# A change to a kernel

A Trainium2 kernel in raw Bass. Each change is traced through the code before it is run; then its result is given, and at the end why.

## The inputs

From the reference program:

~~~python
D_MODEL = 1024
BATCH = 1
SEQ = 1024
DEPTH = 1
MIX_WIDTH = D_MODEL
HG_HEADS = 4
HG_DK = 128
HG_DV = 128
HG_KEY_WIDTH = HG_HEADS * HG_DK
HG_VAL_WIDTH = HG_HEADS * HG_DV
HG_CHUNK = 64
ATT_HEADS = 8
ATT_KV_HEADS = 2
ATT_GROUP = ATT_HEADS // ATT_KV_HEADS
ATT_HD = 64
ATT_Q_WIDTH = ATT_HEADS * ATT_HD
ATT_KV_WIDTH = ATT_KV_HEADS * ATT_HD
WINDOW = 128
ATT_BLOCK = 128
HG_COLS = 2 * HG_KEY_WIDTH + 2 * HG_VAL_WIDTH
ATT_COLS = ATT_Q_WIDTH + 2 * ATT_KV_WIDTH
IN_COLS = HG_COLS + ATT_COLS
D_FF = 2816
CONV_W = 3
EPS = 1e-6
POOL_WINDOWS = (2, 4, 8, 16)
N_POOL_GROUPS = len(POOL_WINDOWS)
POOL_GROUP_DIM = D_MODEL // 8
POOL_W = N_POOL_GROUPS * POOL_GROUP_DIM
FOX_HEADS = 8
FOX_HEAD_DIM = 64
FOX_W = FOX_HEADS * FOX_HEAD_DIM
Q_BLOCK = 128
OFF_POOL = 0
OFF_Q = OFF_POOL + POOL_W
OFF_K = OFF_Q + FOX_W
OFF_V = OFF_K + FOX_W
OFF_F = OFF_V + FOX_W
OFF_GP = OFF_F + FOX_HEADS
OFF_GF = OFF_GP + D_MODEL
IN_W = OFF_GF + D_MODEL
N_MEM = 256
X_HEADS = 4
def setup_inputs(seed=0):
    out = dict(first_inputs(seed))
    for name, value in second_inputs(seed + 1).items():
        if name != "x":
            out[name + "_2"] = value
    return out
def setup_inputs(seed=0):
    import zlib
    import numpy as np
    out = dict(_drawn_inputs(seed))
    spreads = {}
    factors = {'b_attn': 3.208,
     'hg_norm_w': 4.715,
     'sinks': 8.0,
     'norm_ffn_w': 3.562,
     'conv_b': 4.933,
     'conv_b_2': 8.0}
    for name, (base, spread) in spreads.items():
        noise = np.random.default_rng([zlib.crc32(name.encode()), seed]).standard_normal(out[name].shape)
        drawn = base * np.exp(spread * noise) if base else spread * noise
        out[name] = __import__('jax').numpy.asarray(drawn.astype(out[name].dtype))
    for name, factor in factors.items():
        out[name] = (out[name] * factor).astype(out[name].dtype)
    return out
~~~

## The kernel

This version passes the check below. Parts that the changes do not touch are left out, as marked.

~~~python
from contextlib import ExitStack
import concourse.bass as bass
from concourse import mybir
F32 = mybir.dt.float32
F32R = mybir.dt.float32r
BF16 = mybir.dt.bfloat16
I32 = mybir.dt.int32
U8 = mybir.dt.uint8
ALU = mybir.AluOpType
ACT = mybir.ActivationFunctionType
AX = mybir.AxisListType
P = 128
# ... lines 13 to 15 left out
HALF = 512
# ... lines 17 to 23 left out
HG = 4
LEVELS = 7
# ... lines 26 to 87 left out
def program(nc, a, out):
# ... lines 89 to 102 left out
    with ExitStack() as ctx:
# ... lines 104 to 131 left out
        lvl = sb("lvl", [P, LEVELS, P], U8)
# ... lines 133 to 154 left out
        zq1 = dram("zq1", (HG * P, T))
        zf1 = dram("zf1", (HG * P, T))
        zg1 = dram("zg1", (HG * P, T))
# ... lines 158 to 582 left out
        class Join(Stage):
# ... lines 584 to 593 left out
            def tile(self, pe, n):
# ... lines 595 to 600 left out
                if n == 0:
                    pe.wait_ge(*first.lo(1))
                    pe.wait_ge(*first.o_lo(HG - 1))
# ... lines 604 to 1288 left out
                        pool.wait_ge(*self.product(2 * self.GROUPS - 2, 4))
                    elif n < 3:
                        pool.wait_ge(*self.product(2 * self.GROUPS - 1, 4 if slot else 3))
                    else:
                        pool.wait_ge(*self.chunk_done(n - 3))
                    for j in range(5):
                        if j < 4:
                            cols = slice(j * HALF, (j + 1) * HALF)
                            pool.tensor_copy(wh[slot][:, cols], raw[n % 2][:, cols]).then_inc(self.rows_hi.sem, 1)
                        if j:
                            cols = slice((j - 1) * HALF, j * HALF)
                            pool.wait_ge(*self.rows_hi(4 * n + j))
                            ins = pool.tensor_tensor(wl[slot][:, cols], raw[n % 2][:, cols], wh[slot][:, cols].bitcast(F32), ALU.subtract)
                    ins.then_inc(self.rows_ready.sem, 1)
                for c in range(2 * self.GROUPS):
                    units(c)
                for n in range(self.CHUNKS):
                    rows(n)
            def held(self):
                return {self.SLOTS[n % 3]: self.chunk_done(n) for n in range(self.CHUNKS - 3, self.CHUNKS)}
        class First(Stage):
            follows = True
            CHUNKS = (("v", 0, "in1_v_mk", 0), ("mk", 0, "in1_v_mk", 1), ("mk", 1, "mem", 0), ("mv", 0, "mem", 1), ("mv", 1, "mem_g", 0),
                      ("g", 0, "mem_g", 1), ("f", 1, "in1_fq2", 0), ("q", 1, "in1_fq2", 1), ("v", 1, "in1_vg2", 0), ("g", 1, "in1_vg2", 1),
                      ("a", 0, "in1_a_kv", 0), ("kv", 0, "in1_a_kv", 1), ("a", 1, "in1_a2", 0))
            AHEAD = 8
            STEPS = 9
            HEADS_AT = (9, 11, 13)
            def __init__(self, name, enter):
                self.enter = enter
                super().__init__(name)
            @staticmethod
            def parts(what):
                return 1 if what in ("mk", "mv") else 4
            @staticmethod
            def beside(h):
                return range(8) if h < HG - 1 else (0, 1, 2, 3, 5)
            def setup(self):
                c = counter
                n = sum(self.parts(what) for what, _, _, _ in self.CHUNKS)
                self.n = n
                self.h_full, self.h_done = c("project_full", 4), c("project_z_done", 4)
                self.q_full, self.q_done = c("projecttokens_full", n), c("projecttokens_free", n)
                self.zst = [c(f"project_z_stored{j}", 16 * uses) for j, uses in enumerate((2, 2, 11, 10))]
                release("in1_fq", 0, self.h_full, 2, 0)
                release("in1_fq", 1, self.h_full, 4, 0)
                at = 0
                for what, _, seg, pos in self.CHUNKS:
                    at += self.parts(what)
                    release(seg, pos, self.q_full, at, 0)
                self.m_full, self.m_hi, self.m_lo = c("half_acc1", KT), c("half_hi0", KT), c("half_lo0", KT)
                per_head = {"f_loaded": 16, "q_loaded": 16, "v_loaded": 16, "g_loaded": 16, "fk": 2, "scan": 8, "dd": 14, "ex": 7, "mr": 7, "pl": 8, "pr": 8, "e0": 2}
                def s(what):
                    return c("hgrn_" + what, HG * per_head.get(what, 1))
                self.f_loaded, self.q_loaded, self.v_loaded, self.g_loaded = s("f_loaded"), s("q_loaded"), s("v_loaded"), s("g_loaded")
                self.fk, self.lnf, self.scan = s("fk"), s("lnf"), s("scan")
                self.dd, self.ex, self.mr, self.pl, self.pr = s("dd"), s("ex"), s("mr"), s("pl"), s("pr")
                self.e0, self.q0, self.de, self.ke, self.ee = s("e0"), s("q0"), s("de"), s("ke"), s("ee")
                self.tk, self.kc, self.kv, self.st, self.oo = s("tk"), s("kc"), s("kv"), s("st"), s("oo")
                self.vt, self.vc = s("vt"), s("vc")
                self.sq, self.ss, self.l2, self.r2, self.n1, self.n2, self.hi, self.lo = (
                    s(x) for x in ("sq", "ss", "l2", "r2", "n1", "n2", "hi", "lo"))
                self.o_stored, self.o_loaded = s("o_stored"), s("o_loaded")
                def x(j):
                    return XTf[:, j * T:(j + 1) * T]
                self.q, self.v, self.b, self.k, self.KE, self.KET, self.o = (x(j) for j in range(7))
                self.v_odd = self.v.rearrange("p (c a n) -> p c a n", a=2, n=P)[:, :, 1, :]
                self.vt_bank = PS[:, 6, :].rearrange("p (c n) -> p c n", n=P)
                self.E = [x(7), sc(T, T)]
                self.M = [sc(5 * T, T), sc(2 * T, T)]
                self.ST, self.Q0, self.S = sc(0, T), sc(3 * T, T), sc(4 * T, T)
                self.F = self.E[1]
                self.R = self.S
                self.ends = sm[:, 0:NBLK]
                self.g, self.f = aHf[:, 0, :], aHf[:, 1, :]
                self.level = [PS[:, 4, :], PS[:, 5, :]]
                self.w_loaded = [c("attend_loaded0", 64), c("attend_loaded1", 64)]
                self.wV_turned, self.wV_ready, self.o_hi, self.o_lo = c("hgrn_wV_turned", 1), c("hgrn_wV_ready", 1), s("o_hi"), s("o_lo")
                self.s_full, self.m_ready, self.e_done = c("attend_s_full", 16), c("attend_m_ready", 16), c("attend_exp_done", 16)
                self.mx, self.inv, self.p_ready = c("attend_mx", 16), c("attend_inv", 32), c("attend_den", 32)
# ... lines 1369 to 1375 stand in the diff
                self.vz_done = self.q_done(36)
                self.wP = [self.E[1], self.M[1], self.ST]
                self.wPT = [[sc((3 + j) * T + i * HALF, HALF) for i in range(2)] for j in range(2)]
            def lower(self, l):
                return self.M[l % 2][:, 0:HALF]
            def upper(self, l):
                return self.M[l % 2][:, HALF:T]
            def first_tiles(self, pe):
                for h in range(2):
                    for pos in range(2):
                        if h == 0:
                            pe.wait_ge(w_ready[pos], use("in1_fq", pos, 0) + 2)
                        H, L = weights(pos, KT)
                        for k in range(KT):
                            if pos == 0:
                                pe.wait_ge(*self.enter.lo[h](max(k + 1, 4) if h else k + 1))
                            half_tiles(pe, H, L, (0, 1), k, KT, h, (4 * pos + h, 4 * pos + 2 + h), self.h_full if h else None)
                            if h == 0:
                                self.enter.between(pe, pos, k)
            def products(self, pe):
                n = 0
                for what, _, seg, pos in self.CHUNKS:
                    slot = segments[seg][1][pos][0]
                    pe.wait_ge(w_ready[slot], use(seg, pos, 0) + 2)
                    H, L = weights(slot, KT)
                    for part in range(self.parts(what)):
                        pe.wait_ge(*(self.q_done(n - 1) if n >= 2 else self.h_done(1)))
                        bank = PS[:, n % 2, :]
                        tokens, u = (), (UH, UL)
                        if what == "v":
                            tokens = (2 * part, 2 * part + 1)
                        elif what == "mv":
                            tokens, u = (0, 1), UM
                            pe.wait_ge(*self.m_lo(KT))
                        if what == "mk":
                            pe.wait_ge(*self.m_lo(KT))
                            for f in range(2):
                                for k in range(KT):
                                    for j, (w, x) in enumerate(((H, UM[0]), (H, UM[1]), (L, UM[0]))):
                                        mm = pe.matmul(bank[:, f * MEM:(f + 1) * MEM], w[:, k, f * P:(f + 1) * P], x[:, k, :],
                                                       start=(k == 0 and j == 0), stop=(k == KT - 1 and j == 2))
                        elif not tokens:
                            f, h = part // 2, part % 2
                            for k in range(KT):
                                for j, (w, x) in enumerate(((H, UH), (H, UL), (L, UH))):
                                    mm = pe.matmul(bank, w[:, k, f * P:(f + 1) * P], x[:, k, half(h)],
                                                   start=(k == 0 and j == 0), stop=(k == KT - 1 and j == 2))
                        for y, t in enumerate(tokens):
                            out = bank[:, y * CH:(y + 1) * CH]
                            for k in range(KT):
                                for j, (w, x) in enumerate(((H, u[0]), (L, u[0]), (H, u[1]))):
                                    mm = pe.matmul(out, x[:, k, t * P:(t + 1) * P], w[:, k, :],
                                                   start=(k == 0 and j == 0), stop=(k == KT - 1 and j == 2))
                        mm.then_inc(self.q_full.sem, 1)
                        n += 1
                        yield
            def memory_tiles(self, pe):
                pe.wait_ge(*self.enter.by_dve(6))
                for k in range(KT):
                    if k in (0, 2, 4):
                        pe.wait_ge(*self.h_done(k // 2 + 2))
                    if k >= 6:
                        pe.wait_ge(*self.m_lo(k - 5))
                    for b in range(2):
                        tr = pe.transpose(self.memory_tile(k)[:, b * P:(b + 1) * P], MN[:, b, k * P:(k + 1) * P], ident[:])
                    tr.then_inc(self.m_full.sem, 1)
            def memory_tile(self, k):
                return PS[:, 2 + k % 6, 0:MEM]
            def sums(self, pe, h):
                pe.wait_ge(*self.sq(h + 1))
                pe.wait_ge(*self.kc(h + 1))
                if h == HG - 1:
                    pe.wait_ge(*self.wV_ready(1))
                for x in range(2):
                    mm = pe.matmul(pair(1)[:, half(x)], ones[:], self.o[:, half(x)], start=True, stop=True)
                mm.then_inc(self.ss.sem, 1)
            def head_step(self, pe, h, p):
                def c(t, n):
                    return t[:, n * P:(n + 1) * P]
                if p == 0:
# ... lines 1456 to 1464 left out
                if 1 <= p <= LEVELS:
                    l = p - 1
                    pe.wait_ge(*self.mr(h * LEVELS + (l + 1)))
# ... lines 1468 to 1492 left out
                if p == 8:
                    pe.wait_ge(*self.pr(h * 8 + 8))
                    pe.wait_ge(*self.st(h * 7 + 7))
                    pe.wait_ge(*self.q0(h + 1))
# ... lines 1497 to 1506 left out
            def turn_values(self, pe):
                pe.wait_ge(*self.vz_done)
                pe.wait_ge(*self.kc(HG))
# ... lines 1510 to 1512 left out
            def window(self, pe, products):
                def scores(u):
# ... lines 1515 to 1518 left out
                    if u == 0:
                        pe.wait_ge(*self.pr(HG * 8))
# ... lines 1521 to 1526 left out
                    for i in range(4):
                        r, t = i // 2, i % 2
                        rows = slice(r * 64, (r + 1) * 64)
                        mm = pe.matmul(self.scores_at(u)[:, i * CH:i * CH + nk * P], self.wQ[2 * g + t][rows, b * P:(b + 1) * P],
                                       self.wK[g][rows, k0 * P:(k0 + nk) * P], start=True, stop=True)
                    mm.then_inc(self.s_full.sem, 1)
                def turn(u):
                    k0, nk = self.window_keys(u % 8)
                    pe.wait_ge(*self.p_ready(2 * u + 2))
                    pe.wait_ge(*(self.pt_done(u) if u >= 1 else self.l2(HG)))
# ... lines 1537 to 1540 left out
                def values(u):
# ... lines 1542 to 1546 left out
                    pe.wait_ge(*(self.wo_lo(u - 1) if u >= 2 else self.n1(HG)))
# ... lines 1548 to 1552 left out
                for t in range(16 + 3):
                    if t < 16:
                        scores(t)
                    if t == 0:
                        self.sums(pe, HG - 1)
# ... lines 1558 to 1565 left out
            def tensor(self, pe):
# ... lines 1567 to 1572 left out
                for h in range(HG):
                    for p in range(self.STEPS):
# ... lines 1575 to 1577 left out
                        if h == HG - 1 and p == 6:
                            self.turn_values(pe)
                self.window(pe, products)
            def scalar(self, act):
# ... lines 1582 to 1638 left out
                                    store(j, ak1[:, :], z, "k")
                                tile += 1
                            yield
                def load(dst, src, loaded, *names):
                    for name in names:
                        act.wait_ge(*stored[name])
                    act.dma_start(dst, src).then_inc(loaded.sem, 16)
                def load_rows(dst, src, h, loaded, what):
                    load(dst, src[h * P:(h + 1) * P, :], loaded, what + str(h))
                def load_values(h):
                    load(self.v.rearrange("p (c n) -> p c n", c=NBLK), v1.rearrange("(c p) n -> p c n", p=P)[:, :, h * P:(h + 1) * P],
                         self.v_loaded, f"v{h // 2}0", f"v{h // 2}1")
                def logarithm(h):
                    act.wait_ge(*self.fk(h * 2 + 1))
                    act.wait_ge(*(self.mr(h * LEVELS) if h else self.fk(2)))
                    act.activation(self.E[0], self.F if h else self.E[0], ACT.Ln).then_inc(self.lnf.sem, 1)
                evacuated = evacuations()
                for n in range(self.AHEAD):
                    if n == 1:
                        for k in range(KT):
                            act.wait_ge(*self.m_full(k + 1))
                            if k == 0:
                                act.wait_ge(*self.enter.stored[1](32))
                            act.activation(UM[0][:, k, :], self.memory_tile(k), ACT.Copy, scale=pc("mem_g_2", k)).then_inc(self.m_hi.sem, 1)
                    if n == 2:
                        load(self.KE, zf1[0:P, :], self.f_loaded, "f0")
                        load_rows(self.q, zq1, 0, self.q_loaded, "q")
                    if n == 4:
                        logarithm(0)
                    if n == 5:
                        for j in range(2):
                            act.wait_ge(*self.zst[j](uses[j]))
                        load_values(0)
                    next(evacuated)
                for j in range(2, 4):
                    act.wait_ge(*self.zst[j](uses[j]))
                def squares(h):
                    act.wait_ge(*self.oo(h + 1))
                    if h:
                        act.wait_ge(*self.o_stored(16 * h))
                    act.activation(self.o, pair(3), ACT.Square).then_inc(self.sq.sem, 1)
                def log_of_sums(h):
                    act.wait_ge(*self.ss(h + 1))
                    act.activation(self.R, pair(1), ACT.Ln, bias=eps, scale=1.0 / P).then_inc(self.l2.sem, 1)
                def root(h):
                    act.wait_ge(*self.l2(h + 1))
                    act.activation(self.R, self.R, ACT.Exp, scale=-0.5).then_inc(self.r2.sem, 1)
                def head_step(h, p):
                    def decay(l):
                        act.wait_ge(*self.dd(h * 14 + 2 * (l + 1)))
                        act.activation(self.E[l % 2], self.E[l % 2], ACT.Exp).then_inc(self.ex.sem, 1)
                    if p == 0:
                        if h:
                            squares(h - 1)
                            load_values(h)
                        decay(0)
                        act.wait_ge(*self.scan(h * 8 + 8))
                        act.activation(self.ends.rearrange("p (n t) -> p n t", t=1),
                                       self.b.rearrange("p (n t) -> p n t", n=NBLK)[:, :, P - 1:P], ACT.Exp).then_inc(self.e0.sem, 1)
                        act.activation(self.Q0, self.b, ACT.Exp).then_inc(self.e0.sem, 1)
                        act.wait_ge(*self.de(h + 1))
                        act.activation(self.KE, self.KE, ACT.Exp).then_inc(self.ee.sem, 1)
                    if p == 1:
                        decay(1)
                        if h + 1 < HG:
                            act.wait_ge(*self.fk(h * 2 + 2))
                            load_rows(self.f, zf1, h + 1, self.f_loaded, "f")
                    if p == 2:
                        if h:
                            log_of_sums(h - 1)
                            root(h - 1)
                        decay(2)
                    if p == 3:
                        decay(3)
                    if p == 4:
                        act.wait_ge(*self.tk(h + 1))
                        act.activation(self.KET, pair(1), ACT.Copy).then_inc(self.kc.sem, 1)
                        decay(4)
                    if p == 5:
                        if h:
# ... lines 1719 to 1724 stand in the diff
                    if p == 6:
                        decay(6)
                    if p == 7 and h + 1 < HG:
                        act.wait_ge(*self.mr(h * LEVELS + LEVELS))
                        act.wait_ge(*self.q0(h + 1))
                        load_rows(self.q, zq1, h + 1, self.q_loaded, "q")
                    if h == HG - 1:
                        if p == 6:
# ... lines 1733 to 1744 stand in the diff
                    load(self.wQ[t], aq1[t * P:(t + 1) * P, :], self.w_loaded[t // 2], f"a{t}")
                def load_keys(g):
                    for r in range(2):
                        load(self.wK[g][r * 64:(r + 1) * 64, :], ak1[g * 64:(g + 1) * 64, :], self.w_loaded[g], "k")
                for h in range(HG):
                    for p in range(self.STEPS):
                        head_step(h, p)
                        if p == 8 and h + 1 < HG:
                            logarithm(h + 1)
                        if p - 1 in self.beside(h):
                            next(evacuated)
                last = HG - 1
                squares(last)
                def probs(u):
                    nk = self.window_keys(u % 8)[1]
                    act.wait_ge(*self.m_ready(u + 1))
                    nm, den = self.columns(1, u), self.columns(3, u)
                    act.activation(self.columns(2, u), self.columns(2, u), ACT.Exp).then_inc(self.es.sem, 1)
                    for i in range(4):
                        x = self.wP[u % 3][:, i * CH:i * CH + nk * P]
                        e = act.activation(x, x, ACT.Exp, bias=nm[:, i:i + 1], scale=0.125, accum_out=den[:, i:i + 1])
                    e.then_inc(self.e_done.sem, 1)
                def turned(u):
                    n = self.window_keys(u % 8)[1] * HALF
                    act.wait_ge(*self.pt_full(u + 1))
                    if u == 1:
                        act.wait_ge(*self.n1(HG))
                    if u >= 2:
                        act.wait_ge(*self.wo_full(u - 1))
                    act.activation(sc((3 + u % 2) * T, n), pair(1)[:, 0:n], ACT.Copy).then_inc(self.pt_done.sem, 1)
                def high(u):
                    g, b = u // 8, u % 8
                    act.wait_ge(*self.wo_full(u + 1))
                    act.activation(UH[:, 4 + 2 * g:6 + 2 * g, b * P:(b + 1) * P], PS[:, 6 + u % 2, 0:CH].rearrange("p (t n) -> p t n", t=2),
                                   ACT.Copy).then_inc(self.wo_hi.sem, 1)
                for t in range(16 + 4):
                    if 0 <= t - 4 < 16:
                        high(t - 4)
                    if 0 <= t - 2 < 16:
                        turned(t - 2)
                    if t < 16:
                        probs(t)
                    if t in self.HEADS_AT:
                        h = self.HEADS_AT.index(t)
                        act.wait_ge(*self.o_loaded(16))
                        act.activation(UH[:, h, :], ULf[:, h, :], ACT.Copy).then_inc(self.o_hi.sem, 1)
                    if t == 1:
                        root(last)
                    if t == 4:
                        act.wait_ge(*self.n2(HG))
                        act.activation(UH[:, last, :], self.o, ACT.Copy).then_inc(self.hi.sem, 1)
                    if t == 0:
                        log_of_sums(last)
                    if t < self.SPREAD:
                        next(evacuated)
                    if t == self.SPREAD:
                        load_queries(2)
                        load_queries(3)
                        act.wait_ge(*self.o_stored(16 * last))
                        act.dma_start(ULf[:, 0:last, :], o1.rearrange("(k p) t -> p k t", p=P)).then_inc(self.o_loaded.sem, 16)
            def columns(self, what, u):
                return sm[:, what * 8 + (u % 2) * 4:what * 8 + (u % 2) * 4 + 4]
            def vector(self, dve):
                for k in range(KT):
                    dve.wait_ge(*self.m_hi(k + 1))
                    dve.scalar_tensor_tensor(out=UM[1][:, k, :], in0=self.memory_tile(k), scalar=pc("mem_g_2", k), in1=UM[0][:, k, :].bitcast(F32),
                                             op0=ALU.mult, op1=ALU.subtract).then_inc(self.m_lo.sem, 1)
                def halves(t, m):
                    v = t.rearrange("p (n h m) -> p n h m", h=2, m=m)
                    return v[:, :, 0, :], v[:, :, 1, :]
                def evens(t):
                    return t.rearrange("p (n t) -> p n t", n=NBLK)[:, 0::2, :]
                def odds(t):
                    return t.rearrange("p (n t) -> p n t", n=NBLK)[:, 1::2, :]
                def normed(h):
                    dve.wait_ge(*self.r2(h + 1))
                    dve.scalar_tensor_tensor(out=self.o, in0=pair(3), scalar=pc("hg_norm_w"), in1=self.R,
                                             op0=ALU.mult, op1=ALU.mult).then_inc(self.n1.sem, 1)
                def gated(h):
                    dve.wait_ge(*self.n1(h + 1))
                    dve.wait_ge(*self.g_loaded(h * 16 + 16))
                    dve.tensor_tensor(self.o, self.o, self.g, ALU.mult).then_inc(self.n2.sem, 1)
                def head_step(h, p):
                    def exponents(l):
# ... lines 1829 to 1832 left out
                        if l >= 2:
                            dve.wait_ge(*self.mr(h * LEVELS + (l - 1)))
                        dve.tensor_tensor(e0, ref, b0, ALU.subtract).then_inc(self.dd.sem, 1)
                        dve.tensor_tensor(e1, b1, ref, ALU.subtract).then_inc(self.dd.sem, 1)
                    def decayed(l):
# ... lines 1838 to 1842 left out
                        dve.wait_ge(*self.ex(h * LEVELS + (l + 1)))
# ... lines 1844 to 1847 left out
                        dve.tensor_tensor(self.upper(l).rearrange("p (n m) -> p n m", m=m), q1, e1, ALU.mult).then_inc(self.mr.sem, 1)
# ... lines 1849 to 1857 left out
                    if p == 0:
                        dve.wait_ge(*self.f_loaded(h * 16 + 16))
                        if h:
                            dve.wait_ge(*self.mr(h * LEVELS))
# ... lines 1862 to 1889 left out
                    if 1 <= p <= LEVELS:
# ... lines 1891 to 1893 left out
                    if p == 2:
# ... lines 1895 to 1897 left out
                        dve.tensor_tensor(self.Q0, self.q, self.Q0, ALU.mult).then_inc(self.q0.sem, 1)
# ... lines 1899 to 1914 left out
                for h in range(HG):
# ... lines 1916 to 1957 left out
                last = HG - 1
# ... lines 1959 to 2471 left out
        class Chain(Stage):
# ... lines 2473 to 2548 left out
            def scores(self, pe, t):
# ... lines 2550 to 2555 left out
                for b in range(2):
                    q0 = h * HALF + (2 * r + b) * P
                    mm = pe.matmul(self.scores_bank(t)[:, b * MEM:(b + 1) * MEM], self.Q[head][:, q0:q0 + P], self.K[head],
# ... lines 2559 to 2979 left out
        def _(pool):
# ... lines 2981 to 3006 left out
            masks = aLf[:, 1, 0:LEVELS * P]
            pool.memset(masks, 1.0).then_inc(masks_ready, 1)
            pool.wait_ge(masks_ready, 1)
            for last in range(2):
                for l in range(LEVELS):
# ... lines 3012 to 3084 left out
~~~

## The check

Each version is built for the chip and then run in the instruction-level simulator with its race detector on. The run must end, and the outputs must be finite and agree with the reference within bounds. A version can fail by a data race, a semaphore race, a deadlock, NaN or inf, wrong values, a read of memory that it has not written, or a refusal by the build. The simulator fills memory that was never written with NaN and refuses most reads of bytes that still belong to an earlier tile.

## Change 1, to the kernel above

~~~diff
--- before.py
+++ after.py
@@ -1369,7 +1369,7 @@
                 self.pt_full, self.pt_done = c("attend_pt_full", 16), c("attend_pt_copied", 16)
                 self.wo_full, self.wo_hi, self.wo_lo = c("attend_o_full", 16), c("turnheads_hi", 16), c("turnheads_free", 16)
                 self.es = c("join_res1", 16)
-                self.wQ = [self.b, self.k, self.q, self.v]
+                self.wQ = [self.b, self.f, self.q, self.v]
                 self.wK = [self.KE, self.KET]
                 self.wV = self.E[0]
                 self.vz = aLf[:, 1, :]
@@ -1719,6 +1719,9 @@
                             act.wait_ge(*self.n2(h))
                             act.dma_start(o1[(h - 1) * P:h * P, :], self.o).then_inc(self.o_stored.sem, 16)
                         load_rows(self.g, zg1, h, self.g_loaded, "g")
+                        if h == HG - 1:
+                            load_queries(1)
+                            load_keys(0)
                         decay(5)
                         act.wait_ge(*self.vt(h + 1))
                         act.activation(self.v_odd, self.vt_bank, ACT.Copy).then_inc(self.vc.sem, 1)
@@ -1733,12 +1736,8 @@
                             load_queries(0)
                         if p == 7:
                             act.wait_ge(*self.kv(HG))
-                            load_keys(0)
                             load_keys(1)
                         if p == 8:
-                            act.wait_ge(*self.mr(HG * LEVELS))
-                            act.wait_ge(*self.q0(HG))
-                            load_queries(1)
                             act.wait_ge(*self.wV_turned(1))
                             act.activation(self.wV, pair(1), ACT.Copy).then_inc(self.wV_ready.sem, 1)
                 def load_queries(t):
~~~

### Trace

1. Hunks in order.
 - Hunk 1: `self.wQ[1]` becomes `self.f` (`aHf[:, 1, :]`) in place of `self.k`.
 - Hunk 2: at h = 3, p = 5, ScalarE gains `load_queries(1)` (writes f, `w_loaded[0]`) and `load_keys(0)` (writes `wK[0]` = KE, `w_loaded[0]`), between the g load and `decay(5)`.
 - Hunk 3: `load_keys(0)` leaves p = 7; `load_queries(1)` and two waits, `mr(HG * LEVELS)` = mr(28) and `q0(HG)` = q0(4), leave p = 8. What stays there is `wV_turned(1)` and the Copy into `self.wV` = `self.E[0]`.

2. Can the p = 5 loads wait on stores that ScalarE issues only later? Parts run v0 1–4, mk/mv 5–8, g0 –12, f1 –16, q1 –20, v1 –24, g1 –28, a0 –32, kv0 –36, a1 –40. `AHEAD` gives 8, and three heads of 8 give 32, so a0 is out before head 3. `beside(3)` = (0, 1, 2, 3, 5) draws at p = 1, 2, 3, 4, 6; parts 33–36 (kv0) are out by the end of p = 4. Both `stored["a1"]` and `stored["k"]` have their issuers ahead of p = 5 on this queue, so there is no cycle.

3. Is KE free at p = 5? Its last use is the transpose that feeds `act.activation(self.KET, pair(1), ACT.Copy)`, and p = 4 first does `act.wait_ge(*self.tk(h + 1))`, tk(4). The exp on KE and its multiply precede that transpose. Moving only the KE load above `kv(HG)` is sound on these lines; KET still waits for kv.

4. Is f free? Head h + 1's f is loaded after `fk(h * 2 + 2)`, which marks the end of the reads for head h. At h = 3 that load and its wait are skipped, so fk(8) is not waited for by name. The transposed KE, however, carries head 3's keys, which the second fk step makes; tk(4) therefore follows it. f's own load was consumed behind `f_loaded(64)`. The producer lines of fk and ke are left out, but the dependency is the natural one. Other users of `aHf[:, 1, :]` are not printed.

5. Semaphore totals: `w_loaded[0]` receives queries 0 and 1 plus two key DMAs, 4 × 16 = 64, as declared. Only the issue order differs. The wait in `scores` is left out.

6. Removed waits: what else stood behind them? For q, `load_queries(2)` comes at `SPREAD`, after `squares(last)` waited oo(4). TensorE reaches p = 8 only after mr(28) at p = 7 and `pe.wait_ge(*self.q0(h + 1))`, so oo(4) implies both. That closes q, and v likewise.

7. Next neighbour: the Copy into `self.wV`, which is E[0], at p = 8. Who still uses E[0]? `decay(6)` at p = 6 writes `self.E[6 % 2]` = E[0] and raises ex to 28. VectorE's `decayed(6)` waits `ex(h * LEVELS + (l + 1))` = ex(28), reads e0 and e1, and its last product, `q1, e1`, increments mr to 28. mr(28) announces the end of the E[0] reads, and the old code waited for it ahead of the Copy.

8. Does a remaining wait imply mr(28)? `wV_turned(1)` is incremented in `turn_values`, called at `p == 6`. By then TensorE has waited `mr(h * LEVELS + (l + 1))` with l = 5, that is mr(27). `turn_values` itself waits `vz_done` and `kc(4)`, neither of which involves level 6. There is no ScalarE wait from the evacuations after p = 6, since 6 and 7 are not in `beside(3)`.

9. The other candidate is `kv(HG)` at p = 7. It would order the Copy only if TensorE issued the kv products in step 7 or later, after waiting mr(28). That placement is left out. `turn_values` rewrites pair(1) with no state wait printed, and vt occupies bank 6 until `vc` at p = 5, so kv likely follows vc, around step 6, before mr(28). Then nothing orders VectorE's reads of E[0] against ScalarE's write. The overview page of the Trainium skill says engines run in parallel and synchronize only through semaphores.

10. Weighing: the new loads of f and KE look covered by tk(4), and stores cannot deadlock. The exposed place is the wV Copy over E[0], which lost mr(28). Unless kv is issued in TensorE's step 7, this is an unordered write after read. The forecast is a data race there.

Verdict before the run: it fails with a data race (chance of passing: 35 in 100).

### Result

The version failed with a data race.

~~~text
RaceCondition: Single-core race (core 0)
WRITE(XTf_49) without proper synchronization with prior op READ(XTf_49) which is DVE instruction #313, but this WRITE is only synchronized with DVE instructions through #309.
Prior Instruction I-21305 : DVE TensorTensor out=[dt.float32@SC_set+5632:[[6144, 128], [1, 512]]] in=[dt.float32@XTf_49_set+1:[[8192, 128], [2, 512]], dt.float32@XTf_49_set+7169:[[8192, 128], [2, 512]]] op=AluOpType.mult  update:S[hgrn_mr]++1
Current Instruction I-18198 : ACT Activation wait:S[hgrn_wV_turned]>=1 out=[dt.float32@XTf_49_set+7168:[[8192, 128], [1, 1024]]] in=[dt.float32@PS_set+1024:[[4096, 128], [1, 1024]], 0, 1, 0] func=ActivationFunctionType.Copy  update:S[hgrn_wV_ready]++1
~~~

## Trying a fix

Step 7 found this fault, and the run settles step 9's doubt. SC_set+5632 is the upper half of `self.M[0]`; XTf_49_set+7169 lies in E[0]. DVE #313 increments hgrn_mr for level 6 of the last head, while the Copy knows DVE only through #309. It needs mr(28) again.

~~~diff
--- before.py
+++ after.py
@@ -1739,4 +1739,5 @@
                             load_keys(1)
                         if p == 8:
+                            act.wait_ge(*self.mr(HG * LEVELS))
                             act.wait_ge(*self.wV_turned(1))
                             act.activation(self.wV, pair(1), ACT.Copy).then_inc(self.wV_ready.sem, 1)
~~~

The restored wait orders the Copy over E[0] behind VectorE's last product, and it adds no cycle: the exponential behind that product is issued at p = 6, and the original kernel waited at the same place. q0(4) guards no read of E[0], so it stays out. The moved loads of f and KE remain early. The main risk is a hidden race on f, whose release rests on tk(4) and left-out lines, or a later user of `aHf[:, 1, :]`. Chance of passing: 82 in 100.

The patched version passed the check.

The run confirms that the mr(28) wait alone, without q0(4), clears the race; the patched version was not run on a chip. The patch cures the fault, with no more order than the Copy into E[0] needs. It restores one of the two removed waits, so the Copy stays behind level 6's product. Both p = 5 loads are kept, but no run tested either alone, and f's release still rests on left-out lines.

## Why change 1 failed

A write must be ordered after the last read of the bytes it replaces; across engines a wait has to give that order, directly or through other waits. The architecture page of the Trainium skill gives the ground: on a chip the engines run in parallel and only semaphores order them, so the Copy may overwrite exponentials still being read. Before the change, `act.wait_ge(*self.mr(HG * LEVELS))` stood ahead of `load_queries(1)` and protected the later Copy on the same queue too.

The trace in hindsight. The forecast was right. Steps 7 and 8 decided it. Recounted: ex(28), mr(28), mr(27) and 4 × 16 = 64 hold.

Step 9 left open whether `kv(HG)` implied mr(28), resting on left-out lines; the failing run settles it. Step 4's claim about f rested on unprinted fk and ke lines; the patched version keeps both p = 5 loads and passed, so in the simulator f and KE are clear. That pass also fits step 2 on deadlock and step 5 on the count. It does not test the mr(28) half of step 6 on q, because the patch puts that wait back on ScalarE ahead of `load_queries(2)`. The q0(4) wait stays out, and the pass shows that it was not needed beside mr(28).

To carry over. When a load moves earlier and its waits are deleted with it, check every later instruction on that queue for an access that those waits also ordered and that no remaining wait orders, here the Copy into `self.wV`, which aliases `self.E[0]`.
